# A change to a kernel

A Trainium2 kernel in Tile for eight cores. Each change is traced through the code before it is run; then its result is given, and at the end why.

## The inputs

From the reference program:

~~~python
D_MODEL = 1024
BATCH = 1
SEQ = 2048
DEPTH = 1
HEAD_DIM = 64
FOX_HEADS = 8
DIFF_HEADS = 4
FOX_WIDTH = FOX_HEADS * HEAD_DIM
DIFF_WIDTH = DIFF_HEADS * 2 * HEAD_DIM
MIX_WIDTH = FOX_WIDTH + DIFF_WIDTH
IN_WIDTH = 3 * FOX_WIDTH + FOX_HEADS + 3 * DIFF_WIDTH
D_FF = ((8 * D_MODEL // 3 + 255) // 256) * 256
BLOCK_Q = 128
EPS = 1e-6
kernel_name = "fox_diffattn_hybrid_adaln"
_drawn_inputs = setup_float32
def setup_float32(seed: int = 0) -> dict:
    key = jax.random.key(0)
    ks = jax.random.split(key, 20)
    f32 = jnp.float32
    nrm = lambda k, shape, s: jax.random.normal(k, shape, f32) * s
    d = D_MODEL
    return {
        "x": nrm(ks[0], (BATCH, SEQ, d), 1.0),
        "c": nrm(ks[1], (BATCH, d), 1.0),
        "ln1_g": 1.0 + nrm(ks[2], (DEPTH, d), 0.02),
        "ln2_g": 1.0 + nrm(ks[3], (DEPTH, d), 0.02),
        "w_ada": nrm(ks[4], (DEPTH, d, 6 * d), 0.5 * d ** -0.5),
        "b_ada": nrm(ks[5], (DEPTH, 6 * d), 0.02),
        "w_in": nrm(ks[6], (DEPTH, d, IN_WIDTH), d ** -0.5),
        "b_f": 1.5 + nrm(ks[7], (DEPTH, FOX_HEADS), 0.1),
        "fox_qk_g": 1.0 + nrm(ks[8], (DEPTH, 2, HEAD_DIM), 0.02),
        "diff_qk_g": 1.0 + nrm(ks[9], (DEPTH, 2, HEAD_DIM), 0.02),
        "diff_lam": nrm(ks[10], (DEPTH, 4, HEAD_DIM), 0.1),
        "diff_norm_g": 1.0 + nrm(ks[11], (DEPTH, 2 * HEAD_DIM), 0.02),
        "w_out": nrm(ks[12], (DEPTH, MIX_WIDTH, d), MIX_WIDTH ** -0.5),
        "w_gate": nrm(ks[13], (DEPTH, d, D_FF), d ** -0.5),
        "w_up": nrm(ks[14], (DEPTH, d, D_FF), d ** -0.5),
        "w_down": nrm(ks[15], (DEPTH, D_FF, d), D_FF ** -0.5),
    }
def setup_float32(seed=0):
    import zlib
    import numpy as np
    out = dict(_drawn_inputs(seed))
    spreads = {}
    factors = {'ln1_g': 8.0,
     'ln2_g': 8.0,
     'b_f': 8.0,
     'fox_qk_g': 8.0,
     'diff_qk_g': 8.0,
     'diff_lam': 3.723,
     'diff_norm_g': 26.131}
    for name, (base, spread) in spreads.items():
        noise = np.random.default_rng([zlib.crc32(name.encode()), seed]).standard_normal(out[name].shape)
        drawn = base * np.exp(spread * noise) if base else spread * noise
        out[name] = __import__('jax').numpy.asarray(drawn.astype(out[name].dtype))
    for name, factor in factors.items():
        out[name] = (out[name] * factor).astype(out[name].dtype)
    return out
def setup_inputs():
    return {k: jnp.asarray(v).astype(jnp.bfloat16) for k, v in setup_float32(0).items()}
~~~

## The kernel

This version passes the check below. Lines that stand in the diff are not repeated here, as marked.

~~~python
import numpy as np
import concourse.bass as bass
import concourse.tile as tile
from concourse import mybir
AF = mybir.ActivationFunctionType
ALU = mybir.AluOpType
AX = mybir.AxisListType
BF = mybir.dt.bfloat16
FH = mybir.dt.float16
F32 = mybir.dt.float32
PSUM = bass.MemoryType.PSUM
ALL = [list(range(8))]
D = 1024
S = 2048
NF = 22
EPS = 1e-6
SC = 64.0
NEG = -1.0e30
def input_shard_spec():
    return {"w_ada": (None, None, ("core_a", "core_b", "hbm"))}
def kernel(tc, ins, outs):
    nc = tc.nc
    out = outs[0]
    pid = nc.sync.partition_id()
    pidg = nc.gpsimd.partition_id()
    slopes = np.array([2.0 ** (-2.0 * (r // 2 + 1)) for r in range(8)])
    pidx = np.arange(128)
    tab = np.zeros((8, 128, 18), np.float32)
    for r in range(8):
        for t in range(16):
            tab[r, :, t] = slopes[r] / SC * (128 * t + pidx)
# ... lines 32 to 66 stand in the diff
        g2b = perm.tile([128, D], BF, name="g2b")
        mod48 = perm.tile([128, 48], F32, name="mod48")
        r16 = perm.tile([128, 16], F32, name="r16")
        a1 = perm.tile([128, 8], F32, name="a1")
        a2 = perm.tile([128, 8], F32, name="a2")
        vecT = perm.tile([128, 73], F32, name="vecT")
        small = perm.tile([128, 64], F32, name="small")
        modrow = perm.tile([8, 128], F32, name="modrow")
        modrecv = perm.tile([8, 8, 128], F32, name="modrecv")
        gdn = perm.tile([128, 1], F32, name="gdn")
        epsc = perm.tile([128, 1], F32, name="epsc")
        nc.vector.memset(epsc[:], EPS)
        def rstd_of(dst, ssq, n):
            nc.scalar.activation(dst, ssq, AF.Ln, bias=epsc[:], scale=1.0 / n)
            nc.scalar.activation(dst, dst, AF.Exp, scale=-0.5)
        nc.scalar.preload_act_table_set("natural_log_exp_and_others")
        attp = tc.tile_pool(name="attp", bufs=1)
        att = attp.__enter__()
# ... lines 85 to 131 stand in the diff
        cT = vecT[:, 0:8]
        nc.vector.tensor_scalar(small[:, 0:8], cT, -1.0, 80.0, ALU.mult, ALU.min)
        nc.scalar.activation(small[:, 0:8], small[:, 0:8], AF.Exp)
        nc.vector.tensor_scalar(small[:, 0:8], small[:, 0:8], 1.0, None, ALU.add)
        nc.vector.reciprocal(small[:, 8:16], small[:, 0:8])
        condh = perm.tile([128, 8], FH, name="condh")
        nc.vector.tensor_tensor(condh[:], cT, small[:, 8:16], ALU.mult)
# ... lines 139 to 145 stand in the diff
        for q in range(2):
            nc.scalar.activation(junk[:], xst[:, q, :], AF.Square, accum_out=ss[:, q:q + 1])
        pay = perm.tile([128, 8], F32, name="pay")
# ... lines 149 to 162 stand in the diff
        nc.vector.scalar_tensor_tensor(a1[:], mod48[:, 8:16], 1.0, vecT[:, 8:16], ALU.add, ALU.mult)
        nc.vector.scalar_tensor_tensor(a2[:], mod48[:, 32:40], 1.0, vecT[:, 16:24], ALU.add, ALU.mult)
        nc.vector.tensor_scalar(gdn[:], vecT[:, 72:73], 0.8, None, ALU.mult)
        wp = early.tile([128, 8, 449], FH, name="wp")
        for k in range(8):
            if k % 2 == 0:
                nc.vector.tensor_scalar(wp[:, k, :], wraw[:, k, :], a1[:, k:k + 1], None, ALU.mult)
            else:
                nc.scalar.activation(wp[:, k, :], wraw[:, k, :], AF.Copy, scale=a1[:, k:k + 1])
        shb = early.tile([128, 8, 128], FH, name="shb")
        nc.vector.tensor_copy(shb[:], mod48[:, 0:8].unsqueeze(2).to_broadcast([128, 8, 128]))
        psbias = pp.tile([128, 449], F32, name="psbias", tag="u")
        for k in range(8):
            nc.tensor.matmul(psbias[:], shb[:, k, :], wraw[:, k, :], start=(k == 0), stop=(k == 7))
        bbc = early.tile([128, 449], F32, name="bbc")
        nc.vector.tensor_copy(bbc[:], psbias[:])
# ... lines 179 to 185 stand in the diff
        for i in range(2):
            nc.vector.scalar_tensor_tensor(gk[0:64, i:i + 1], gt4[:, 2 * i:2 * i + 1], 0.125,
                                           gt4[:, 2 * i + 1:2 * i + 2], ALU.mult, ALU.mult)
        lprod = early.tile([128, 2, 64], F32, name="lprod")
        lsum = early.tile([128, 2], F32, name="lsum")
        sj = perm.tile([128, 1], F32, name="sj")
        lv = lamb[:].rearrange("p (a b) f -> p a b f", b=2)
        nc.vector.tensor_tensor(lprod[:], lv[:, :, 0, :], lv[:, :, 1, :], ALU.mult)
        nc.vector.tensor_reduce(lsum[:], lprod[:], axis=AX.X, op=ALU.add)
        nc.scalar.activation(lsum[:], lsum[:], AF.Exp)
        nc.vector.tensor_tensor(sj[:], lsum[:, 1:2], lsum[:, 0:1], ALU.subtract)
        nc.vector.tensor_scalar(sj[:], sj[:], -0.2, None, ALU.add)
        nc.vector.scalar_tensor_tensor(sj[:], sj[:], pc[:, 17:18], pc[:, 16:17], ALU.mult, ALU.add)
        for dst, base in ((g1b, 16), (g2b, 40)):
            for h in range(2):
                dg = early.tile([128, 4, 128], BF, name="dg", tag="dg", bufs=2)
                psd = pp.tile([128, 512], F32, name="psd", tag="s1", bufs=2)
                for i in range(4):
# ... lines 204 to 303 stand in the diff
            for m, col in ((0, 96), (1, 32)):
                nc.vector.tensor_scalar(ms[:, :, col], mx[:, m, :], -1.0 / SC, None, ALU.mult)
            ps = pp.tile([128, 512], FH, name="psmx", tag="tp")
# ... lines 307 to 313 stand in the diff
            started = [False, False]
            nk = 4 * c + 4
            for m in (0, 1):
                for kt in range(nk):
                    q0 = max(0, kt - 4 * c)
                    n = 512 - 128 * q0
                    ps = pp.tile([128, 512], F32, name="ps2", tag="s2", bufs=2)
                    kc, ki = divmod(kt, 4)
                    nc.tensor.matmul(ps[:, 0:n], K[kc][m][:, 128 * ki:128 * ki + 128], Q[c][m][:, 128 * q0:512], start=True, stop=(kt < 4 * c))
                    if kt >= 4 * c:
                        nc.tensor.matmul(ps[:, 0:128], idb[:], maskT[:], start=False, stop=True)
                    pt = att.tile([128, 512], BF, name="pt", tag="pt", bufs=4)
                    nc.scalar.activation(pt[:, 0:n], ps[:, 0:n], AF.Exp)
                    for q in range(q0, 4):
                        if m == 0:
                            o, b, rhs = fox[q], 1, V[:, kt, 0:65]
                        else:
                            o, b, rhs = dif[q], (0 if q < 3 else 1), V[:, kt, 65:194]
# ... lines 332 to 337 stand in the diff
            d3 = po[0][:, 0:387].rearrange("p (q e) -> p q e", e=129)
            nc.vector.reciprocal(ri[:, 0:4], fx[:, :, 0])
            nc.vector.reciprocal(ri[:, 4:7], d3[:, :, 128])
            nc.vector.reciprocal(ri[:, 7:8], po[1][:, 128:129])
            nc.vector.tensor_scalar(ri[:, 4:8], ri[:, 4:8], sj[:], None, ALU.mult)
            nc.vector.tensor_tensor(at[:, :, 0:64], fx[:, :, 1:65], ri[:, 0:4].unsqueeze(2).to_broadcast([128, 4, 64]), ALU.mult)
            nc.vector.tensor_tensor(at[:, 0:3, 64:192], d3[:, :, 0:128], ri[:, 4:7].unsqueeze(2).to_broadcast([128, 3, 128]), ALU.mult)
            nc.vector.tensor_scalar(at[:, 3, 64:192], po[1][:, 0:128], ri[:, 7:8], None, ALU.mult)
            rv = recv[c // 2][64 * (c % 2):64 * (c % 2) + 64, :, :]
# ... lines 347 to 372 stand in the diff
            rstd_of(s4[:], s4[:], 128)
            dn = late.tile([128, 4, 128], BF, name="dn", tag="dn", bufs=1)
            nc.vector.tensor_tensor(dn[:], dsum[:], s4[:].unsqueeze(2).to_broadcast([128, 4, 128]), ALU.mult)
            ps = pp.tile([128, 8, 128], BF, name="psmt", tag="tp")
            fo = late.tile([128, 4, 128], BF, name="fo", tag="fo", bufs=1)
            nc.gpsimd.tensor_copy(fo[:].rearrange("p a (j c) -> p a j c", j=2), rv[:, :, :, 0:64])
            for k in range(4):
# ... lines 380 to 386 stand in the diff
                po = pp.tile([128, 512], F32, name="pso", tag=f"po{h}")
                for k in range(8):
                    nc.tensor.matmul(po[:], mixT[:, k, :], wout[:, k, 512 * h:512 * h + 512], start=(k == 0), stop=(k == 7))
                hs = slice(512 * h, 512 * h + 512)
# ... lines 391 to 397 stand in the diff
            ps = pp.tile([128, 8, 128], BF, name="psht", tag="tp")
            for k in range(8):
                nc.tensor.transpose(ps[:, k, :], hn[:, 128 * k:128 * k + 128], idb[:])
# ... lines 401 to 407 stand in the diff
        down = late2.tile([128, NF, D], BF, name="down")
# ... lines 409 to 414 stand in the diff
                nf = min(4, NF - f0)
                pg = pp.tile([128, 4, 128], F32, name="pg", tag="s1", bufs=2)
                pu = pp.tile([128, 4, 128], F32, name="pu", tag="s2", bufs=2)
                for w, p in ((gate, pg), (up, pu)):
                    for i in range(nf):
                        f = f0 + i
                        for k in range(8):
                            nc.tensor.matmul(p[:, i, :], w[:, k, 128 * f:128 * f + 128], h2T[g][:, k, :], start=(k == 0), stop=(k == 7))
# ... lines 423 to 429 stand in the diff
                    nc.tensor.matmul(py[:], actT[:, f, :], down[:, f, 512 * h:512 * h + 512], start=(f == 0), stop=(f == NF - 1))
                hs = slice(512 * h, 512 * h + 512)
                yt = late.tile([128, 512], F32, name="yt", tag="sl", bufs=2)
                nc.vector.tensor_tensor(yt[:], py[:], g2b[:, hs], ALU.mult)
                nc.vector.tensor_tensor(og[:, hs], yt[:], x2[:, g, hs], ALU.add)
                og8 = late2.tile([128, 8, 512], BF, name="og8", tag="og8", bufs=1)
                with tc.collective(replica_groups=ALL, shared_outs=[og8[:]], sems=1) as cc:
                    inc = cc.remote_dma_broadcast_einops(og8[:], og[:, hs], remote_sem=cc.sems[0], repeat="R p f -> S p R f")
                    cc.wait_inc(cc.sems[0], inc, acquire=[og8[:]])
                ov = out[0].rearrange("(g a s p) d -> g a p s d", g=2, a=8, s=8)
                for a in range(8):
                    nc.sync.dma_start(ov[g, a][:, :, hs], og8[16 * a:16 * a + 16, :, :])
        late2p.__exit__(None, None, None)
        latep.__exit__(None, None, None)
~~~

## The check

Each version is built for the chip and then run in the instruction-level simulator with its race detector on. The run must end, and the outputs must be finite and agree with the reference within bounds. A version can fail by a data race, a semaphore race, a deadlock, NaN or inf, wrong values, a read of memory that it has not written, or a refusal by the build. The simulator fills memory that was never written with NaN and refuses most reads of bytes that still belong to an earlier tile. Tile gives a tile its slot at its first write; tiles of one tag take their slots in the order in which the code first writes them, while other ready work may be reordered; a deadlock over slots is found when the kernel is built. The race detector takes semaphore waits and drains, with what follows from them, as order. Queue order serves between TensorE's matmuls and transposes, except in the row-tile case below; on another engine it does not order a compute instruction's write after an earlier compute instruction's read, whatever the distance. It also counts as data races, when nothing orders them, two engines on one PSUM bank and 32-partition quadrant, reads included; two matmuls from different row tiles of one tiling mode into one bank and quadrant; and two Pool instructions in which different Q7 cores both read or both write the same 16 partitions, the cores being counted from each operand's start partition. A wait on an engine's compute instruction covers its earlier compute instructions. Most reads of SBUF or PSUM bytes last written under another tensor's name are refused, padding included.

## Change 1, to the kernel above

~~~diff
--- before.py
+++ after.py
@@ -32,35 +32,32 @@
         tab[r, :, 16] = 1.0 if r % 2 == 0 else 0.0
         tab[r, :, 17] = 0.0 if r % 2 == 0 else 1.0
     tabd = nc.inline_tensor(tab, name="percore")
-    idn = nc.inline_tensor(np.eye(128, dtype=np.float32), name="ident")
-    maskn = np.zeros((128, 512), np.float32)
-    maskn[:, 384:] = np.where(pidx[None, :] <= pidx[:, None], 0.0, NEG)
-    maskd = nc.inline_tensor(maskn, name="cmask")
-    trid = nc.inline_tensor((pidx[:, None] <= pidx[None, :]).astype(np.float32), name="trim")
-    mtd = nc.inline_tensor(np.where(pidx[:, None] <= pidx[None, :], 0.0, NEG).astype(np.float32), name="cmaskt")
+    cst = np.zeros((128, 4, 128), np.float32)
+    cst[:, 0] = np.eye(128)
+    cst[:, 1] = pidx[:, None] <= pidx[None, :]
+    cst[:, 2] = np.where(pidx[:, None] <= pidx[None, :], 0.0, NEG)
+    cst[:, 3] = np.where(pidx[None, :] <= pidx[:, None], 0.0, NEG)
+    cstd = nc.inline_tensor(cst, name="consts")
     with (
         tc.tile_pool(name="perm", bufs=1) as perm,
         tc.tile_pool(name="psum", bufs=1, space=PSUM) as pp,
         tc.tile_pool(name="dram", bufs=1, space=bass.MemoryType.DRAM) as dram,
     ):
-        idf = perm.tile([128, 128], F32, name="idf")
+        csf = perm.tile([128, 2, 128], F32, name="csf")
+        idf = csf[:, 0, :]
+        trif = csf[:, 1, :]
         idb = perm.tile([128, 128], BF, name="idb")
         idh = perm.tile([128, 128], FH, name="idh")
-        trif = perm.tile([128, 128], F32, name="trif")
         onesf = perm.tile([128, 128], F32, name="onesf")
         onesb = perm.tile([128, 128], BF, name="onesb")
         cmask = perm.tile([128, 512], BF, name="cmask")
+        maskT = perm.tile([128, 128], BF, name="maskT")
         pc = perm.tile([128, 18], F32, name="pc")
-        nc.gpsimd.dma_start(idf[:], idn[:])
-        nc.vector.tensor_copy(idb[:], idf[:])
-        nc.vector.tensor_copy(idh[:], idf[:])
-        nc.gpsimd.dma_start(trif[:], trid[:])
-        nc.gpsimd.dma_start(cmask[:], maskd[:])
-        maskT = perm.tile([128, 128], BF, name="maskT")
-        nc.gpsimd.dma_start(maskT[:], mtd[:])
         nc.vector.memset(onesf[:], 1.0)
         nc.vector.memset(onesb[:], 1.0)
         gate = perm.tile([128, 8, 2816], BF, name="gate")
+        wout = perm.tile([128, 8, D], BF, name="wout")
+        recv = [perm.tile([128, 8, 192], BF, name=f"recv{g}") for g in range(2)]
         xown = perm.tile([128, 2, D], BF, name="xown")
         x2 = perm.tile([128, 2, D], F32, name="x2")
         g1b = perm.tile([128, D], BF, name="g1b")
@@ -85,47 +82,68 @@
         earlyp = tc.tile_pool(name="early", bufs=1, side="right")
         early = earlyp.__enter__()
         vec = early.tile([128, 128], BF, name="vec")
+        nc.sync.dma_start(csf[:], cstd[:, 0:2, :])
         nc.sync.dma_start(vec[0:8, :], ins["c"][0].rearrange("(a b) -> a b", b=128))
-        wada = early.tile([128, 8, 768], BF, name="wada")
-        wsrc = ins["w_ada"][0].rearrange("(k p) n -> p k n", p=128)
-        nc.sync.dma_start(vec[24:72, :], ins["b_ada"][0].rearrange("(a b) -> a b", b=128))
         nc.sync.dma_start(vec[8:16, :], ins["ln1_g"][0].rearrange("(a b) -> a b", b=128))
         nc.sync.dma_start(vec[16:24, :], ins["ln2_g"][0].rearrange("(a b) -> a b", b=128))
+        nc.sync.dma_start(vec[24:72, :], ins["b_ada"][0].rearrange("(a b) -> a b", b=128))
         nc.sync.dma_start(vec[72:73, :], ins["diff_norm_g"][0].unsqueeze(0))
-        nc.sync.dma_start(wada[:, 0:4, :], wsrc[:, 0:4, :])
-        nc.sync.dma_start(wada[:, 4:8, :], wsrc[:, 4:8, :])
-        xst = early.tile([128, 2, D], BF, name="xst")
+        xst = early.tile([128, 2, D], BF, name="xst", tag="xT1")
         x0 = ins["x"][0]
         nc.sync.dma_start(xst[:], x0[bass.ds(pid * 256, 256), :].rearrange("(q p) d -> p q d", p=128))
-        nc.sync.dma_start(pc[:], tabd[bass.ds(pid, 1), :, :].rearrange("a p c -> (a p) c"))
+        wada = [early.tile([128, 4, 768], BF, name=f"wada{i}", tag=f"xT{2 + i}") for i in range(2)]
+        wsrc = ins["w_ada"][0].rearrange("(k p) n -> p k n", p=128)
+        for k in range(0, 8, 2):
+            nc.sync.dma_start(wada[k // 4][:, k % 4:k % 4 + 2, :], wsrc[:, k:k + 2, :])
+        xn = []
+        def loadx(t):
+            xt = early.tile([128, D], BF, name=f"xn{t}", tag="xn", bufs=5)
+            nc.sync.dma_start(xt[:], x0[128 * t:128 * t + 128, :])
+            xn.append(xt)
+        for t in range(4):
+            loadx(t)
         wraw = early.tile([128, 8, 449], BF, name="wraw")
         w0 = ins["w_in"][0].rearrange("(k p) n -> p k n", p=128)
         for dst, n, off in ((0, 64, pid * 64), (64, 64, pid * 64 + 512), (128, 64, pid * 64 + 1544),
                             (192, 64, pid * 64 + 2056), (256, 1, pid + 1536), (257, 64, pid * 64 + 1024),
                             (321, 128, (pid // 2) * 128 + 2568)):
             nc.sync.dma_start(wraw[:, :, dst:dst + n], w0[:, :, bass.ds(off, n)], allow_slow_non_contiguous=True)
-        xn = []
-        for t in range(16):
-            xt = early.tile([128, D], BF, name=f"xn{t}", tag="xn", bufs=6)
-            nc.sync.dma_start(xt[:], x0[128 * t:128 * t + 128, :])
-            xn.append(xt)
+        nc.sync.dma_start(pc[:], tabd[bass.ds(pid, 1), :, :].rearrange("a p c -> (a p) c"))
         bfb = early.tile([128, 1], BF, name="bfb")
         nc.sync.dma_start(bfb[:], ins["b_f"][:, bass.ds(pid, 1)].to_broadcast([128, 1]), allow_slow_non_contiguous=True)
-        gq = early.tile([128, 2], BF, name="gq")
         gqt = early.tile([4, 64], BF, name="gqt")
         nc.sync.dma_start(gqt[0:2, :], ins["fox_qk_g"][0])
         nc.sync.dma_start(gqt[2:4, :], ins["diff_qk_g"][0])
+        for t in range(4, 16):
+            loadx(t)
         lamb = early.tile([128, 4, 64], BF, name="lamb")
         nc.sync.dma_start(lamb[:], ins["diff_lam"][:].to_broadcast([128, 4, 64]))
+        csl = early.tile([128, 2, 128], F32, name="csl")
+        nc.sync.dma_start(csl[:], cstd[:, 2:4, :])
+        nc.vector.tensor_copy(idb[:], idf)
+        nc.vector.tensor_copy(idh[:], idf)
         xv = x0.rearrange("(g a s p) d -> g a s p d", g=2, a=8, s=8)
         for g in range(2):
             nc.sync.dma_start(
                 xown[:, g, :],
                 xv[g][:, bass.ds(pid, 1), :, :].rearrange("a s p d -> a (s p) d"),
             )
+        nc.sync.dma_start(wout[:], ins["w_out"][0].rearrange("(k p) n -> p k n", p=128))
         gsrc = ins["w_gate"][0].rearrange("(k p) n -> p k n", p=128)
         for k in range(8):
             nc.sync.dma_start(gate[:, k, :], gsrc[:, k, :])
+        xT = {}
+        def xtrans(t):
+            c, q = divmod(t, 4)
+            if q == 0:
+                xT[c] = early.tile([128, 8, 512], BF, name=f"xT{c}", tag=f"xT{c}")
+            ps = pp.tile([128, 8, 128], BF, name="psx", tag=("s1", "s2")[t % 2], bufs=2)
+            for k in range(8):
+                nc.tensor.transpose(ps[:, k, :], xn[t][:, 128 * k:128 * k + 128], idb[:])
+            if t % 3 == 2:
+                nc.scalar.copy(xT[c][:, :, 128 * q:128 * q + 128], ps[:])
+            else:
+                nc.vector.tensor_copy(xT[c][:, :, 128 * q:128 * q + 128], ps[:])
         psv = pp.tile([128, 80], BF, name="psv", tag="tp")
         nc.tensor.transpose(psv[:, 0:73], vec[0:73, :], idb[0:73, 0:73])
         nc.vector.tensor_copy(vecT[:], psv[:, 0:73])
@@ -139,7 +157,7 @@
         psm = pp.tile([128, 8], F32, name="psm", tag="u")
         for j in range(6):
             for k in range(8):
-                nc.tensor.matmul(psm[:, j:j + 1], wada[:, k, 128 * j:128 * j + 128], condh[:, k:k + 1],
+                nc.tensor.matmul(psm[:, j:j + 1], wada[k // 4][:, k % 4, 128 * j:128 * j + 128], condh[:, k:k + 1],
                                  start=(k == 0), stop=(k == 7))
         junk = early.tile([128, D], BF, name="junk")
         ss = small[:, 16:18]
@@ -149,14 +167,16 @@
         rstd_of(pay[:, 6:8], ss, D)
         nc.vector.tensor_copy(pay[:, 0:6], psm[:, 0:6])
         psr = pp.tile([8, 128], F32, name="psr", tag="tp")
-        nc.tensor.transpose(psr[:], pay[:], idf[:])
+        nc.tensor.transpose(psr[:], pay[:], idf)
         nc.vector.tensor_copy(modrow[:], psr[:])
         with tc.collective(replica_groups=ALL, shared_outs=[modrecv[:]], sems=1) as cc:
             inc = cc.remote_dma_broadcast_einops(modrecv[:], modrow[:], remote_sem=cc.sems[0], repeat="R p f -> S p R f")
             cc.wait_inc(cc.sems[0], inc, acquire=[modrecv[:]])
+        for t in range(16):
+            xtrans(t)
         psb = pp.tile([128, 8, 8], F32, name="psb", tag="tp")
         for r in range(8):
-            nc.tensor.transpose(psb[:, r, :], modrecv[:, r, :], idf[0:8, 0:8])
+            nc.tensor.transpose(psb[:, r, :], modrecv[:, r, :], csf[0:8, 0, 0:8])
         nc.vector.tensor_tensor(mod48[:].rearrange("p (r j) -> p r j", j=6), psb[:, :, 0:6],
                                 vecT[:, 24:72].rearrange("p (r j) -> p r j", j=6), ALU.add)
         nc.vector.tensor_copy(r16[:].rearrange("p (r j) -> p r j", j=2), psb[:, :, 6:8])
@@ -179,7 +199,7 @@
         nc.vector.tensor_tensor(bbc[:, 256:257], bbc[:, 256:257], bfb[:], ALU.add)
         psg = pp.tile([64, 4], BF, name="psg", tag="tp")
         nc.tensor.transpose(psg[:], gqt[:], idb[0:4, 0:4])
-        gk = perm.tile([96, 2], F32, name="gk")
+        gk = perm.tile([97, 2], F32, name="gk")
         gt4 = perm.tile([64, 4], F32, name="gt4")
         nc.vector.tensor_copy(gt4[:], psg[:])
         nc.vector.memset(gk[:], 1.0)
@@ -204,100 +224,89 @@
                     nc.vector.tensor_scalar(dg[:, i, :], idb[:], mod48[:, base + 4 * h + i:base + 4 * h + i + 1], None, ALU.mult)
                 nc.tensor.matmul(psd[:], onesb[:], dg[:].rearrange("p a b -> p (a b)"), start=True, stop=True)
                 nc.scalar.copy(dst[:, 512 * h:512 * h + 512], psd[:])
+        nc.vector.memset(cmask[:, 0:384], 0.0)
+        nc.vector.tensor_copy(cmask[:, 384:512], csl[:, 1, :])
+        nc.vector.tensor_copy(maskT[:], csl[:, 0, :])
         V = att.tile([128, 16, 194], BF, name="V")
         nc.gpsimd.memset(V[:, :, 0:1], 1.0)
         nc.gpsimd.memset(V[:, :, 193:194], 1.0)
-        stg = [att.tile([128, 4, 4, 96], FH, name=f"stg{i}") for i in range(2)]
+        stg = [att.tile([128, 4, 4, 98], FH, name=f"stg{i}") for i in range(2)]
         mst = [att.tile([128, 4, 128], FH, name=f"mst{i}") for i in range(2)]
         for i in range(2):
-            nc.gpsimd.memset(stg[i][:], 0.0)
-            nc.gpsimd.memset(stg[i][:, :, 0, 64:67], SC)
+            nc.gpsimd.memset(stg[i][:, :, :, 64:98], 0.0)
+            nc.gpsimd.memset(stg[i][:, :, 0, 64:66], SC)
             nc.gpsimd.memset(stg[i][:, :, 2, 64:65], SC)
+            nc.gpsimd.memset(stg[i][:, :, 1, 96:97], SC)
+            nc.gpsimd.memset(stg[i][:, :, 3, 96:97], SC)
             nc.gpsimd.memset(mst[i][:], 0.0)
         Q, K = [], []
         for c in range(4):
             Q.append([att.tile([97, 512], FH, name=f"Q{m}{c}") for m in range(2)])
             K.append([att.tile([97, 512], FH, name=f"K{m}{c}") for m in range(2)])
-            for m in range(2):
-                nc.gpsimd.memset(K[c][m][96:97, :], SC)
-        xT = [early.tile([128, 8, 512], BF, name=f"xT{c}") for c in range(4)]
-        lfacc = att.tile([128, 17], F32, name="lfacc")
-        nc.vector.memset(lfacc[:, 0:1], 0.0)
-        recv = [att.tile([128, 8, 192], BF, name=f"recv{g}") for g in range(2)]
-        def xtrans(t):
-            c, q = divmod(t, 4)
-            ps = pp.tile([128, 8, 128], BF, name="psx", tag="tp")
-            for k in range(8):
-                nc.tensor.transpose(ps[:, k, :], xn[t][:, 128 * k:128 * k + 128], idb[:])
-            if t % 2 == 0:
-                nc.vector.tensor_copy(xT[c][:, :, 128 * q:128 * q + 128], ps[:])
-            else:
-                nc.scalar.copy(xT[c][:, :, 128 * q:128 * q + 128], ps[:])
+        carry = att.tile([128, 4], F32, name="carry")
+        nc.vector.memset(carry[:, 0:1], 0.0)
         def inproj(c):
             st = stg[c % 2]
-            us = []
             ssq = att.tile([128, 4, 4], F32, name="ssq", tag="ssq", bufs=2)
-            zf = att.tile([128, 4], F32, name="zf", tag="zf", bufs=2)
+            u = att.tile([128, 4, 257], F32, name="u", tag="u", bufs=2)
             for q in range(4):
                 t = 4 * c + q
                 ps = pp.tile([128, 449], F32, name="psu", tag="u")
                 for k in range(8):
                     nc.tensor.matmul(ps[:], xT[c][:, k, 128 * q:128 * q + 128], wp[:, k, :], start=(k == 0), stop=(k == 7))
-                u = att.tile([128, 257], F32, name="u", tag="u", bufs=5)
-                nc.vector.scalar_tensor_tensor(u[:], ps[:, 0:257], r16[:, t:t + 1], bbc[:, 0:257], ALU.mult, ALU.add)
+                nc.vector.scalar_tensor_tensor(u[:, q, :], ps[:, 0:257], r16[:, t:t + 1], bbc[:, 0:257], ALU.mult, ALU.add)
                 nc.vector.scalar_tensor_tensor(V[:, t, 1:193], ps[:, 257:449], r16[:, t:t + 1], bbc[:, 257:449], ALU.mult, ALU.add)
                 sq = att.tile([128, 4, 64], F32, name="sq", tag="sq", bufs=2)
-                nc.scalar.activation(sq[:], u[:, 0:256].rearrange("p (a b) -> p a b", b=64), AF.Square)
+                nc.scalar.activation(sq[:], u[:, q, 0:256].rearrange("p (a b) -> p a b", b=64), AF.Square)
                 nc.vector.tensor_reduce(ssq[:, q, :], sq[:], axis=AX.X, op=ALU.add)
-                nc.gpsimd.tensor_copy(zf[:, q:q + 1], u[:, 256:257])
-                us.append(u)
+                yield 8 * 449
             rs = att.tile([128, 4, 4], F32, name="rs", tag="rs", bufs=2)
             rstd_of(rs[:], ssq[:], 64)
             az = att.tile([128, 4], F32, name="az", tag="az", bufs=2)
             lf = att.tile([128, 4], F32, name="lf", tag="lf", bufs=2)
-            nc.gpsimd.tensor_scalar(az[:], zf[:], -1.0, None, ALU.mult)
-            nc.gpsimd.tensor_scalar(lf[:], zf[:], 0.0, None, ALU.min)
-            nc.vector.tensor_tensor(az[:], az[:], zf[:], ALU.min)
+            zf = u[:, :, 256]
+            nc.vector.scalar_tensor_tensor(az[:], zf, -1.0, zf, ALU.mult, ALU.min)
             nc.scalar.activation(az[:], az[:], AF.Exp)
             nc.scalar.activation(az[:], az[:], AF.Ln, bias=1.0)
-            nc.gpsimd.tensor_tensor(lf[:], lf[:], az[:], ALU.subtract)
-            for q in range(4):
-                t = 4 * c + q
-                nc.gpsimd.tensor_tensor(lfacc[:, t + 1:t + 2], lfacc[:, t:t + 1], lf[:, q:q + 1], ALU.add)
+            nc.vector.scalar_tensor_tensor(lf[:], zf, 0.0, az[:], ALU.min, ALU.subtract)
             pscum = pp.tile([128, 4], F32, name="pscum", tag="tp")
-            nc.tensor.matmul(pscum[:], trif[:], lf[:], start=True, stop=False)
-            nc.tensor.matmul(pscum[:], onesf[:], lfacc[:, 4 * c:4 * c + 4], start=False, stop=True)
-            cm = att.tile([128, 4], F32, name="cm", tag="cm", bufs=2)
-            nc.vector.tensor_scalar(cm[:], pscum[:], -1.0 / SC, None, ALU.mult)
-            for i in range(3):
-                nc.gpsimd.tensor_copy(st[:, :, 1, 64 + i], cm[:])
-                if i < 2:
-                    nc.gpsimd.tensor_tensor(cm[:], cm[:], st[:, :, 1, 64 + i], ALU.subtract)
+            nc.tensor.matmul(pscum[:], trif, lf[:], start=True, stop=False)
+            for q in range(3):
+                nc.tensor.matmul(pscum[:, q + 1:4], onesf[:], lf[:, q:q + 1].to_broadcast([128, 3 - q]), start=False, stop=False)
+            nc.tensor.matmul(pscum[:], onesf[:], carry[:, c:c + 1].to_broadcast([128, 4]), start=False, stop=True)
+            if c < 3:
+                ls = att.tile([128, 1], F32, name="ls", tag="ls", bufs=2)
+                nc.vector.tensor_reduce(ls[:], lf[:], axis=AX.X, op=ALU.add)
+                nc.vector.tensor_tensor(carry[:, c + 1:c + 2], carry[:, c:c + 1], ls[:], ALU.add)
+            nc.vector.tensor_scalar(st[:, :, 1, 64], pscum[:], -1.0 / SC, None, ALU.mult)
+            nc.vector.scalar_tensor_tensor(st[:, :, 1, 65], pscum[:], -1.0 / SC, st[:, :, 1, 64], ALU.mult, ALU.subtract)
             nc.gpsimd.tensor_copy(st[:, :, 3, 64], pc[:, 4 * c:4 * c + 4])
             for q in range(4):
-                nc.vector.tensor_tensor(st[:, q, :, 0:64], us[q][:, 0:256].rearrange("p (a b) -> p a b", b=64),
+                nc.vector.tensor_tensor(st[:, q, :, 0:64], u[:, q, 0:256].rearrange("p (a b) -> p a b", b=64),
                                         rs[:, q, :].unsqueeze(2).to_broadcast([128, 4, 64]), ALU.mult)
             for i, (dst, m) in enumerate(((Q, 0), (K, 0), (Q, 1), (K, 1))):
-                ps = pp.tile([96, 512], FH, name="psq", tag="tp")
+                ps = pp.tile([97, 512], FH, name="psq", tag="tp")
                 for q in range(4):
-                    nc.tensor.transpose(ps[:, 128 * q:128 * q + 128], st[:, q, i, :], idh[:])
+                    nc.tensor.transpose(ps[:, 128 * q:128 * q + 128], st[:, q, i, 0:97], idh[:])
                 if dst is Q:
-                    nc.vector.tensor_copy(dst[c][m][0:96, :], ps[:])
+                    nc.vector.tensor_copy(dst[c][m][0:96, :], ps[0:96, :])
                 else:
-                    nc.scalar.activation(dst[c][m][0:96, :], ps[:], AF.Copy, scale=gk[:, m:m + 1])
-        def attention(c):
+                    nc.scalar.activation(dst[c][m][:], ps[:], AF.Copy, scale=gk[:, m:m + 1])
+                yield 512
+        def pass1(c):
             pm = att.tile([128, 2, 4, 4], F32, name="pm", tag="pm", bufs=2)
-            jk = att.tile([128, 512], BF, name="jk", tag="jk", bufs=1)
             for m in range(2):
                 for q in range(4):
                     for kc in range(c + 1):
                         n = 512 if kc < c else 128 * (q + 1)
                         ps = pp.tile([128, 512], F32, name="ps1", tag="s1", bufs=2)
-                        nc.tensor.matmul(ps[:, 0:n], Q[c][m][0:67, 128 * q:128 * q + 128], K[kc][m][0:67, 0:n], start=True, stop=True)
+                        nc.tensor.matmul(ps[:, 0:n], Q[c][m][0:66, 128 * q:128 * q + 128], K[kc][m][0:66, 0:n], start=True, stop=True)
                         if kc < c:
                             nc.vector.tensor_reduce(pm[:, m, q, kc:kc + 1], ps[:], axis=AX.X, op=ALU.max)
                         else:
+                            jk = att.tile([128, 512], BF, name="jk", tag="jk", bufs=1)
                             nc.vector.tensor_tensor_reduce(jk[:, 0:n], ps[:, 0:n], cmask[:, 512 - n:512], 1.0, NEG, ALU.add, ALU.max, pm[:, m, q, kc:kc + 1])
+                        yield n
             mx = att.tile([128, 2, 4], F32, name="mx", tag="mx", bufs=2)
             nc.vector.tensor_reduce(mx[:], pm[:, :, :, 0:c + 1], axis=AX.X, op=ALU.max)
             ms = mst[c % 2]
@@ -307,7 +316,9 @@
             for q in range(4):
                 nc.tensor.transpose(ps[:, 128 * q:128 * q + 128], ms[:, q, :], idh[:])
             nc.vector.tensor_copy(Q[c][0][96:97, :], ps[96:97, :])
-            nc.vector.tensor_copy(Q[c][1][96:97, :], ps[32:33, :])
+            nc.scalar.copy(Q[c][1][96:97, :], ps[32:33, :])
+            yield 512
+        def pass2(c):
             po = [pp.tile([128, 512], F32, name=f"po{i}", tag=f"po{i}") for i in range(2)]
             fox = [po[1][:, 129 + 65 * q:129 + 65 * q + 65] for q in range(4)]
             dif = [po[0][:, 129 * q:129 * q + 129] for q in range(3)] + [po[1][:, 0:129]]
@@ -332,6 +343,7 @@
                         nc.tensor.matmul(o, pt[:, 128 * (q - q0):128 * (q - q0) + 128], rhs, start=not started[b],
                                          stop=(kt == 4 * c + q), skip_group_check=True)
                         started[b] = True
+                    yield n + (n // 128) * (65 if m == 0 else 129)
             at = att.tile([128, 4, 192], BF, name="at", tag="at", bufs=2)
             ri = att.tile([128, 8], F32, name="ri", tag="ri", bufs=2)
             fx = po[1][:, 129:389].rearrange("p (q e) -> p q e", e=65)
@@ -347,26 +359,37 @@
             with tc.collective(replica_groups=ALL, shared_outs=[rv], sems=1) as cc:
                 inc = cc.remote_dma_broadcast_einops(rv, at[:], remote_sem=cc.sems[0], rearrange="R (S pl) q c -> S (q pl) R c")
                 cc.wait_inc(cc.sems[0], inc, acquire=[rv])
-        for t in range(16):
-            xtrans(t)
-        for c in range(4):
-            inproj(c)
-            attention(c)
+            yield 0
+        tot_in = 4 * 8 * 449 + 4 * 512
+        def tot1(c):
+            return 8 * 512 * c + 2 * 1280 + 512
+        def tot2(c):
+            return (8 * c) * 512 + 2 * 1280 + (16 * c + 10) * 194
+        def merge(*streams):
+            live = [[0, tot, g] for g, tot in streams]
+            while live:
+                s = min(live, key=lambda e: e[0] / e[1])
+                try:
+                    s[0] += next(s[2])
+                except StopIteration:
+                    live.remove(s)
+        merge((inproj(0), tot_in))
+        merge((inproj(1), tot_in), (pass1(0), tot1(0)))
+        merge((inproj(2), tot_in), (pass1(1), tot1(1)), (pass2(0), tot2(0)))
+        merge((inproj(3), tot_in), (pass1(2), tot1(2)), (pass2(1), tot2(1)))
         earlyp.__exit__(None, None, None)
         latep = tc.tile_pool(name="late", bufs=1, side="right", reuse_waits="tile")
         late = latep.__enter__()
-        wout = late.tile([128, 8, D], BF, name="wout")
         up = late.tile([128, 8, 2816], BF, name="up")
-        nc.sync.dma_start(wout[:], ins["w_out"][0].rearrange("(k p) n -> p k n", p=128))
         usrc = ins["w_up"][0].rearrange("(k p) n -> p k n", p=128)
         for k in range(8):
             nc.sync.dma_start(up[:, k, :], usrc[:, k, :])
-        h2T = []
-        for g in range(2):
+        h2T = [None, None]
+        def outproj(g):
             rv = recv[g][:].rearrange("p (h j) c -> p h j c", j=2)
             dsum = late.tile([128, 4, 128], F32, name="dsum", tag="dsum", bufs=1)
             nc.vector.tensor_tensor(dsum[:], rv[:, :, 0, 64:192], rv[:, :, 1, 64:192], ALU.add)
-            dsq = late.tile([128, 4, 128], F32, name="dsq", tag="dsq", bufs=1)
+            dsq = late.tile([128, 4, 128], F32, name="dsq", tag="sl", bufs=2)
             nc.scalar.activation(dsq[:], dsum[:], AF.Square)
             s4 = late.tile([128, 4], F32, name="s4", tag="s4", bufs=2)
             nc.vector.tensor_reduce(s4[:], dsq[:], axis=AX.X, op=ALU.add)
@@ -380,7 +403,7 @@
                 nc.tensor.transpose(ps[:, k, :], fo[:, k, :], idb[:])
             for k in range(4):
                 nc.tensor.transpose(ps[:, 4 + k, :], dn[:, k, :], idb[:])
-            mixT = late.tile([128, 8, 128], BF, name="mixT", tag="mixT", bufs=1)
+            mixT = late.tile([128, 8, 128], BF, name="mixT", tag="mh", bufs=1)
             nc.vector.tensor_copy(mixT[:, 0:4, :], ps[:, 0:4, :])
             nc.vector.tensor_scalar(mixT[:, 4:8, :], ps[:, 4:8, :], gdn[:], None, ALU.mult)
             for h in range(2):
@@ -391,7 +414,7 @@
                 nc.vector.tensor_tensor(x2[:, g, hs], po[:], g1b[:, hs], ALU.mult)
                 nc.vector.tensor_tensor(x2[:, g, hs], x2[:, g, hs], xown[:, g, hs], ALU.add)
             s1 = late.tile([128, 1], F32, name="s1", tag="s1t", bufs=2)
-            hn = late.tile([128, D], BF, name="hn", tag="hn", bufs=1)
+            hn = late.tile([128, D], BF, name="hn", tag="mh", bufs=1)
             nc.scalar.activation(hn[:], x2[:, g, :], AF.Square, accum_out=s1[:])
             rstd_of(s1[:], s1[:], D)
             nc.scalar.activation(hn[:], x2[:, g, :], AF.Copy, scale=s1[:])
@@ -401,7 +424,10 @@
             ht = late.tile([128, 8, 128], BF, name=f"h2T{g}")
             for k in range(8):
                 nc.vector.tensor_scalar(ht[:, k, :], ps[:, k, :], a2[:, k:k + 1], mod48[:, 24 + k:25 + k], ALU.mult, ALU.add)
-            h2T.append(ht)
+            h2T[g] = ht
+        merge((pass1(3), tot1(3)), (pass2(2), tot2(2)))
+        outproj(0)
+        merge((pass2(3), tot2(3)))
         attp.__exit__(None, None, None)
         late2p = tc.tile_pool(name="late2", bufs=1, reuse_waits="tile")
         late2 = late2p.__enter__()
@@ -409,6 +435,7 @@
         dsrc = ins["w_down"][0].rearrange("(f p) n -> p f n", p=128)
         for f in range(0, NF, 2):
             nc.sync.dma_start(down[:, f:f + 2, :], dsrc[:, f:f + 2, :])
+        outproj(1)
         for g in range(2):
             actT = late.tile([128, NF, 128], BF, name="actT", tag="actT", bufs=1)
             for f0 in range(0, NF, 4):
@@ -423,7 +450,7 @@
                 sl = late.tile([128, 4, 128], F32, name="sl", tag="sl", bufs=2)
                 nc.scalar.activation(sl[:, 0:nf, :], pg[:, 0:nf, :], AF.Silu)
                 nc.vector.tensor_tensor(actT[:, f0:f0 + nf, :], sl[:, 0:nf, :], pu[:, 0:nf, :], ALU.mult)
-            og = late.tile([128, D], BF, name="og", tag="og", bufs=1)
+            og = late.tile([128, D], BF, name="og", tag="mh", bufs=1)
             for h in range(2):
                 py = pp.tile([128, 512], F32, name="py", tag=f"po{h}")
                 for f in range(NF):
~~~

### Trace

1. Hunks in order.
   - Four constants merge into `cst` and arrive as `csf` (identity, triangle) and `csl` (two masks). `idf` and `trif` become views. `wout` and `recv` move to `perm`.
   - Loads move to the sync queue. `xst` takes tag xT1, `wada` becomes two tiles on xT2 and xT3, and `xn` goes from 6 to 5 buffers.
   - `xtrans` moves up, on tags s1/s2. `psm` indexes `wada[k // 4]`. `gk` becomes 97 rows.
   - `stg` becomes 98 wide with SC in K's column 96. The bias has two fp16 parts. `carry` replaces `lfacc`, and `u` is one tile.
   - `inproj`, `pass1` and `pass2` become generators run by `merge`.
   - `outproj(g)` is split around `pass2(3)`. Tags sl and mh are shared.

2. Constants. The slices `cst[:, 0]` to `cst[:, 3]` hold the eye, `p <= j`, the old `mtd` formula and the last 128 columns of `maskn`. `cmask[:, 0:384]` is set to 0 and 384:512 copied from `csl[:, 1, :]`; `maskT` comes from `csl[:, 0, :]`. The sync loads are F32 to F32. The Trainium skill's DMA page allows a casting DMA only from GpSimd, so is any sync load a cast? None is; the bf16 casts are Vector copies.

3. Shared tags. `xst` is 4096 B in the 8192 B slot xT1, and its last reads are the two Square activations. `wada[0]` and `wada[1]` are 6144 B each in xT2 and xT3; the last reads are the 48 `psm` matmuls. `xT[1]` is first written at t=4, `xT[2]` at t=8, `xT[3]` at t=12, all traced after those reads. Each xT tile is wholly written by its four `xtrans` before `inproj`. Order of first writes in each tag follows the code.

4. Can five `xn` slots deadlock? Loads t=0..4 fit. t=5 needs `xn[0]` free, which needs `xtrans(0)`: `idb` (from `csf`, first on the queue), a psx bank and xT0. PE work ahead of it needs `vec`, `xst` and `wada`, all loaded earlier. `wraw`, `pc`, `bfb`, `gqt` precede t=5 too. `lamb` and `csl` come after t=15, but their consumers are traced after all transposes. No cycle.

5. PSUM: u 1, tp 1, s1 2, s2 2, po0, po1 make 8 banks. `psx` is 8·128·2 = 2048 B, one bank. Across generator yields only `po` stays live, in one `pass2` at a time; `psu`, `pscum`, `psq`, `ps1`, `ps2` and `psmx` finish within a step. `pso` of `outproj(0)` follows `pass2(2)` and precedes `pass2(3)` in code order.

6. SBUF in bytes, 32 B padding, limit about 212,800.
   - perm: 3680 through `pc`, gate 45056, wout 16384, recv 6144, xown 4096, x2 8192, g1b and g2b 4096, mod48 to `small` 896, modrow and modrecv 4608, seven small tiles 224: 93376.
   - att: V 6208, stg 6272, mst 2048, Q and K 16384, carry 32, ssq 128, u 8256, sq 2048, rs/az/lf/ls 320, pm 256, jk 1024, mx 64, pt 4096, at 3072, ri 64: 50272.
   - early: vec 256, xT 32768, xn 10240, wraw 7200, bfb 32, gqt 128, lamb 512, csl 1024, junk 2048, wp 7200, shb 2048, bbc 1824, lprod 512, lsum 32, dg 2048: 67872.
   - Sum 211520, leaving about 1,300.
   - late: up 45056, dsum 2048, sl 4096, s4 and s1t 128, dn and fo 2048, mh 2048, h2T 4096, actT 5632: 65152. With att, 208800. With late2 (45056 + 8192 = 53248), 211776, leaving about 1,000. It fits.

7. Are all K and Q rows defined? `stg` columns 64:98 are zeroed, 0:64 are written each chunk, and the transpose reads 0:97. Q m=0 has SC at 64,65; K m=0 has the two parts there and SC at 96. Q m=1 has SC at 64; K m=1 has the slope there and SC at 96. Columns 66:96 are zero. `gk` is 1.0 from row 64, so row 96 of K stays SC through `scale=gk[:, m:m + 1]`. Q row 96 comes from `pass1`, before `pass2` reads 97 rows. `pass1` reads 0:66, covering every bias row.

8. Two bias parts: column 64 is fp16(-pscum/SC), column 65 is `-pscum/SC - st64`, the residual with the right sign. Even at a cumulative sum of 1000 the value is near 16 and about 22 bits remain, ample.

9. Cumulative sum. `scalar_tensor_tensor(az, zf, -1, zf, mult, min)` is -|z|; `lf` is min(z,0) - ln(1+exp(-|z|)). The first matmul opens columns 0:4; q=0 adds to 1:4, q=1 to 2:4, q=2 to 3:4, and `carry` to all four. The skill's PSUM page says a write without `first_mm` adds where the bit is set, and the opening matmul set all four columns. `carry[:, c+1]` is written for c=0,1,2; column 0 is memset. Could the partial-column group be refused? It lies inside the open group, and the last matmul spans it all; no printed line refuses it.

10. Merge dependencies. `pass1(0)` follows `inproj(0)`; `pass2(0)` runs beside `pass1(1)` and needs only chunk 0; `pass1(3)` follows `inproj(3)`. All totals are nonzero: tot1(0) = 3072. Each generator runs to its end; in `pass2` the collective stands before `yield 0`. V for `pass2(c)` was written by earlier `inproj` calls.

11. Operands. `nc.scalar.copy(Q[c][1][96:97, :], ps[32:33, :])` reads PSUM on Scalar, which is allowed. It shares a bank with the Vector copy at 96:97, a different quadrant, and Tile serialises these two, a same-bank pair of two engines within one tile, in any case. GpSimd touches only SBUF. Each two-input Vector instruction has at most one PSUM tensor.

12. Late tags. mh runs mixT, hn, mixT, hn, og, og; each predecessor's last reader is traced before the next first write. sl runs dsq, dsq, then sl and yt, with two buffers. `outproj(0)` needs `recv[0]` from chunks 0 and 1; `outproj(1)` follows `pass2(3)` and the att exit, and `recv[1]` now lives in perm.

13. Forecast: no fault met. The riskiest new access is the reuse of xT1..xT3 by `xst` and `wada`, closed by `for t in range(16): xtrans(t)` standing after their last reads. Leftover risk: the tight space and the broadcast, partial-column accumulation in `pscum`.

Verdict before the run: it passes the check (chance of passing: 80 in 100).

### Result

The version passed the check.

## Why change 1 passed

A near version deadlocked:

~~~text
concourse.bass_interp.DeadlockException: Deadlock detected!
Tile xT1_334 (needed by I-344, InstTensorCopy from kernel.py::146) is waiting for a slot of tag 'xT1' (without tag= or offset=, a tile's tag is its name) of pool 'early' (bufs=1); all of that tag's slots are held by xst_149.
Tile psx_376 (needed by I-377, InstMatmult from kernel.py::142) is waiting for a slot of tag 's1' of pool 'psum' (bufs=2); all of that tag's slots are held by psx_335, psx_355.
Tile psx_386 (needed by I-387, InstMatmult from kernel.py::142) is waiting for a slot of tag 's2' of pool 'psum' (bufs=2); all of that tag's slots are held by psx_345, psx_365.
[cut]
~~~

From that version to this one:

~~~diff
--- before.py
+++ after.py
@@ -160,5 +160,5 @@
                 nc.tensor.matmul(psm[:, j:j + 1], wada[k // 4][:, k % 4, 128 * j:128 * j + 128], condh[:, k:k + 1],
                                  start=(k == 0), stop=(k == 7))
-        junk = early.tile([128, D], BF, name="junk", tag="xn", bufs=5)
+        junk = early.tile([128, D], BF, name="junk")
         ss = small[:, 16:18]
         for q in range(2):
~~~

The place most easily broken is the slot of `tag="xT1"`. `xst` holds it first, and `xT[1]` needs it at `xtrans(4)`. `xst` is released only after its last readers, the two `nc.scalar.activation(junk[:], xst[:, q, :], AF.Square, ...)`, and those write `junk`.

Here `junk = early.tile([128, D], BF, name="junk")` has its own slot, so the Squares wait for no `xn` release.

In the near version `junk` was the seventeenth tile of `tag="xn", bufs=5`. Slots are taken in the code's order of first writes. The loads `xn0` to `xn15` are written before `junk`, so `junk` had to wait for twelve `xn` tiles to be released. Those are freed only by the transposes of `xtrans`. From t=8 on these need a `psx` bank of s1 or s2, and all four banks are held until the copies for t=4 to 7, which write `xT[1]`, have read them. Those copies wait for `xst`, `xst` for the Squares, the Squares for `junk`: a cycle.

The message prints one end of it: `xT1_334` waits while the slot is "held by xst_149", and the `psx` tiles that wait on s1 and s2 are the link from there back to `xn`. The wait of `junk` for an `xn` slot is not among the printed lines; it follows from the one differing line and the order of first writes.

The rule, slots given at first write in code order within a tag, is stated in the section on the check; the message agrees.

The trace in hindsight. The forecast was right. Steps 3 and 4 decided it: step 3 names "the two Square activations" as the last reads of `xst`, and step 4 finds no cycle. Neither names the output of those Squares, `junk`, whose own slot keeps the chain open; step 6 merely counts its 2048 B.

Step 4 is true but stops short at "`xtrans(0)`: `idb` (from `csf`, first on the queue), a psx bank and xT0": it follows the chain only for t=5. Freeing `xn[8]` needs a psx bank that a copy into `xT[1]` must release first, hence the Squares. Its words "PE work ahead of it needs `vec`, `xst` and `wada`" touch `xst` through `pay` alone.

The pass settles step 9's doubt about partial-column accumulation in the simulator, and the tight space of step 6. On the chip both are not run.

To carry over. When a change lets a staging tile share a tag with a later tile, follow the staging tile's last readers to the slots of their outputs as well, junk outputs included, and check that none waits for the later tile.
